# A change to a kernel

A Trainium2 kernel in Tile. Each change is traced through the code before it is run; then its result is given, and at the end why.

## The inputs

From the reference program:

~~~python
D_MODEL = 1024
BATCH = 1
SEQ = 1024
DEPTH = 1
DEC_BATCH = 8
DEC_SEQ = 4
PAST_LEN = 1024
PAGE_SIZE = 128
N_HEADS = 8
HEAD_DIM = 64
ATT_WIDTH = N_HEADS * HEAD_DIM
CONV_WIDTH = 512
CONV_K = 31
FFN_HIDDEN = -(-8 * D_MODEL // (3 * 256)) * 256
Q_BLOCK = 128
FORGET_BIAS = 7.0
EPS = 1e-6
NEG_INF = -1e30
Q_OFF = 0
K_OFF = Q_OFF + ATT_WIDTH
V_OFF = K_OFF + ATT_WIDTH
F_OFF = V_OFF + ATT_WIDTH
GLU_OFF = F_OFF + N_HEADS
GA_OFF = GLU_OFF + 2 * CONV_WIDTH
GB_OFF = GA_OFF + D_MODEL
N_IN = GB_OFF + D_MODEL
kernel_name = 'fox_conformer_gated_hybrid_step'
~~~

The reference program's inputs, by name, type and shape:

~~~text
x_prompt: float32 [1, 1024, 1024]
x_sample: float32 [8, 4, 1024]
c_prompt: float32 [1, 1024]
c_sample: float32 [8, 1024]
cache_k: float32 [1, 80, 128, 8, 64]
cache_v: float32 [1, 80, 128, 8, 64]
cache_logf: float32 [1, 80, 128, 8]
state_conv: float32 [1, 8, 30, 512]
page_table: int32 [8, 8]
rms1_g: float32 [1, 1024]
rms2_g: float32 [1, 1024]
w_ada: float32 [1, 1024, 6144]
b_ada: float32 [1, 6144]
w_in: float32 [1, 1024, 4616]
b_in: float32 [1, 4616]
dw_w: float32 [1, 31, 512]
dw_b: float32 [1, 512]
ln_g: float32 [1, 512]
ln_b: float32 [1, 512]
w_pa: float32 [1, 512, 1024]
w_pb: float32 [1, 512, 1024]
b_pb: float32 [1, 1024]
w_o: float32 [1, 1024, 1024]
w_ffn_in: float32 [1, 1024, 5632]
w_ffn_out: float32 [1, 2816, 1024]
final_g: float32 [1024]
~~~

## The kernel

This version passes the check below.

~~~python
from contextlib import ExitStack
import numpy as np
import concourse.bass as bass
import concourse.tile as tile
from concourse import mybir
from concourse._compat import with_exitstack
F32 = mybir.dt.float32
F32R = mybir.dt.float32r
I32 = mybir.dt.int32
AF = mybir.ActivationFunctionType
OP = mybir.AluOpType
PSUM = bass.MemoryType.PSUM
DRAM = bass.MemoryType.DRAM
P = 128
D = 1024
NP = 1024
DB, DT = 8, 4
NS = DB * DT
T = NP + NS
H, HD = 8, 64
CW, KC = 512, 31
KL = KC - 1
FF = 2816
NPG = 8
NPHYS = 80
KD = D // P
HT = FF // P
EPS = 1e-6
NEG = -1e30
TP = 7
CH = ((0, 384), (384, 384), (768, 288))
ONPOOL = ((1, 3, 5, 7), (1, 3, 5, 7), (1, 4, 6))
ENDS = ((656, 400), (0, 400), (400, 256))
UW = KL + NP + DB * (KL + DT)
V_RMS1, V_RMS2, V_FIN, V_BPB = 0, 8, 16, 24
V_DWB, V_LNG, V_LNB = 32, 36, 40
V_BQ, V_BK, V_BA, V_BB, V_BGA, V_BGB = 44, 48, 52, 56, 60, 68
V_ADA, V_DW = 76, 124
V_N = V_DW + 4 * KC
C_ID, C_ONE, C_MASK, C_SEL, C_BT, C_BSEL, C_TJ, C_HM, C_NM, C_BM, C_TR = (
    0, 128, 256, 384, 640, 672, 928, 932, 940, 944, 960)
C_N = 964
def _consts():
    c = np.zeros((P, C_N), np.float32)
    c[:, C_ID:C_ID + P] = np.eye(P)
    c[:, C_ONE:C_ONE + P] = 1.0
    i = np.arange(P)
    c[:, C_MASK:C_MASK + P] = np.where(i[None, :] > i[:, None], -NEG, 0.0)
    hp, bb, h2, t = i // 32, i // 8 % 4, i // 4 % 2, i % 4
    for g in range(2):
        b, h = 4 * g + bb, 2 * hp + h2
        c[b * 8 + h, C_SEL + g * P + i] = 1.0
        for j in range(4):
            c[b * 4 + j, C_BSEL + g * P + i] = 1.0
        c[i, C_BM + g * 8 + b] = 1.0
    r = np.arange(NS)
    c[:NS, C_BT:C_BT + NS] = (r[:, None] // 4 == r[None, :] // 4) & (r[:, None] <= r[None, :])
    c[r, C_TJ + r % 4] = 1.0
    c[i, C_HM + 2 * hp + h2] = 1.0
    c[:, C_NM:C_NM + 4] = np.where(np.arange(4)[None, :] > t[:, None], NEG, 0.0)
    c[i, C_TR + t] = 1.0
    return c
@with_exitstack
def hybrid_step(ctx, tc, xT, cT, vec, bvf, con, stT, ptab, ptabr, kcT, vc, lfc, w_ada, w_in, w_vfa, w_vfb,
                w_pa, w_pb, w_o, w_fi, w_fo, yT, kT, vO, vsO, lfO, ucp, ucs):
    nc = tc.nc
    pe, act, dve, pool, sp = nc.tensor, nc.scalar, nc.vector, nc.gpsimd, nc.sync
    def mkpool(**kw):
        return tc.alloc_tile_pool(reuse_waits="tile", **kw)
    cst = mkpool(name="cst", bufs=1)
    wp = mkpool(name="wp", bufs=1)
    ap = mkpool(name="ap", bufs=1)
    dram = ctx.enter_context(tc.tile_pool(name="dram", bufs=1, space=DRAM))
    psp = ctx.enter_context(tc.tile_pool(name="psp", bufs=1, space=PSUM))
    mm_tags = ["mm"]
    def ps_mm():
        mm_tags.append(mm_tags.pop(0))
        return psp.tile([P, 512], F32, name="mm", tag=mm_tags[-1], bufs=2)
    def ps_s():
        return psp.tile([P, 512], F32, name="pss", tag="S", bufs=2)
    def ps_tr():
        return psp.tile([P, 512], F32, name="ptr", tag="tr", bufs=2)
    st_tags = ["st"]
    def ps_st():
        st_tags.append(st_tags.pop(0))
        return psp.tile([P, 512], F32, name="pst", tag=st_tags[-1], bufs=1)
    def ps_pv():
        return psp.tile([P, 512], F32, name="ppv", tag="pv", bufs=1)
    def ev(pool_, tag, bufs, shape=(P, 384)):
        return pool_.tile(list(shape), F32, name=tag, tag=tag, bufs=bufs)
    C = cst.tile([P, C_N], F32, name="con")
    V = cst.tile([P, V_N], F32, name="vec")
    cTt = cst.tile([P, KD, 32], F32, name="cT")
    mod = cst.tile([P, 48, 9], F32, name="mod")
    gP = cst.tile([P, 2, KD], F32, name="gP")
    gS = cst.tile([P, 2, KD, DB], F32, name="gS")
    ident = C[:, C_ID:C_ID + P]
    ones = C[:, C_ONE:C_ONE + P]
    sm = mkpool(name="sm", bufs=1)
    x0 = mkpool(name="x0", bufs=1)
    xt = []
    sp.dma_start(cTt, cT.rearrange("p (k r) -> p k r", k=KD))
    in_order = tc.keep_in_program_order
    def load_x(c):
        o, n = CH[c]
        t = x0.tile([P, KD, n], F32, name=f"x{c}")
        in_order(sp.dma_start(t, xT[:, KD * o:KD * (o + n)].rearrange("p (k n) -> p k n", k=KD)))
        xt.append(t)
    act.activation(cTt, cTt, AF.Silu)
    wap = mkpool(name="wap", bufs=1, side="right")
    def ada(i, pl, tag, bufs, psum):
        ps = psum()
        for k in range(KD):
            w = pl.tile([P, KD, P], F32, name="wa", tag=tag, bufs=bufs).rearrange("p a b -> p (a b)")
            d = sp.dma_start(w, w_ada[k * P:(k + 1) * P, i * 1024:(i + 1) * 1024])
            if i < 2:
                in_order(d)
            for g in range(4):
                pe.matmul(ps[32 * g:32 * g + 32, :256], cTt[:, k, :], w[:, g * 256:(g + 1) * 256],
                          start=(k == 0), stop=(k == KD - 1))
        s = ev(wp, "gev", 4)
        act.copy(s[:, :256], ps[:, :256])
        pt = psum()
        for q in range(2):
            pe.transpose(pt[:, q * P:(q + 1) * P], s[:, q * P:(q + 1) * P], ident)
        src = pt[:, :256].rearrange("p (q g r) -> p g q r", q=2, g=4)[:, :, :, 0:9]
        b = V[:, V_ADA + i * 8:V_ADA + i * 8 + 8].rearrange("p (g q) -> p g q", g=4)
        dve.tensor_tensor(mod[:, i * 8:(i + 1) * 8, :].rearrange("p (g q) r -> p g q r", g=4),
                          src, b.unsqueeze(3).broadcast_to([P, 4, 2, 9]), OP.add)
    def gains(i, vcol, sc):
        g = V[:, vcol:vcol + KD]
        dve.scalar_tensor_tensor(gP[:, i, :], mod[:, sc:sc + KD, 0], 1.0, g, op0=OP.add, op1=OP.mult)
        dve.scalar_tensor_tensor(gS[:, i, :, :], mod[:, sc:sc + KD, 1:9], 1.0,
                                 g.unsqueeze(2).broadcast_to([P, KD, DB]), op0=OP.add, op1=OP.mult)
    def rstd(s, n, denom):
        nb = -(-n // P)
        nf = n // P
        v = sm.tile([P, 4], F32, name="rv", tag="rv", bufs=2)
        if n % P:
            pool.memset(v, 1.0)
        ps = ps_st()
        for b in range(nb):
            m = min(P, n - b * P)
            pe.matmul(ps[:m, b:b + 1], s[:, b * P:b * P + m], ones[:, 0:1], start=True, stop=True)
        dve.tensor_scalar(v[:, :nf], ps[:, :nf], 1.0 / denom, EPS, OP.mult, OP.add)
        if n % P:
            dve.tensor_scalar(v[:n % P, nf:nb], ps[:n % P, nf:nb], 1.0 / denom, EPS, OP.mult, OP.add)
        v = v[:, :nb]
        y = sm.tile([P, 4], F32, name="ry", tag="ry", bufs=2)[:, :nb]
        t = sm.tile([P, 4], F32, name="rt", tag="rt", bufs=2)[:, :nb]
        dve.tensor_scalar(t.bitcast(I32), v.bitcast(I32), 1, None, OP.logical_shift_right)
        dve.tensor_scalar(y.bitcast(I32), t.bitcast(I32), -1.0, float(0x5F3759DF), OP.mult, OP.add)
        for _ in range(3):
            dve.tensor_tensor(t, y, y, OP.mult)
            dve.scalar_tensor_tensor(t, t, -0.5, v, op0=OP.mult, op1=OP.mult)
            dve.scalar_tensor_tensor(y, t, 1.5, y, op0=OP.add, op1=OP.mult)
        dg = sm.tile([P, 400], F32, name="dg", tag="dg", bufs=1)
        pr = ps_st()
        for b in range(nb):
            m = min(P, n - b * P)
            dve.tensor_scalar(dg[:m, b * P:b * P + m], ident[:m, :m], y[:m, b:b + 1], None, OP.mult)
            pe.matmul(pr[:, b * P:b * P + m], ones[:m, :], dg[:m, b * P:b * P + m], start=True, stop=True)
        return pr
    def sumsq(tiles, n, eng=dve):
        s = sm.tile([P, 400], F32, name="ssum", tag="ssum", bufs=2)
        for i, t in enumerate(tiles):
            if i == 0:
                act.activation(s[:, :n], t, AF.Square)
            else:
                q = ev(sm, "sq", 2, (P, 400))
                act.activation(q[:, :n], t, AF.Square)
                eng.tensor_tensor(s[:, :n], s[:, :n], q[:, :n], OP.add)
        return s
    A = {}
    def act_tiles(c):
        n = CH[c][1]
        return (ap.tile([P, KD, n], F32R, name=f"ah{c}", tag=f"ah{c}", bufs=1),
                ap.tile([P, KD, n], F32R, name=f"al{c}", tag=f"al{c}", bufs=1))
    def modulate(c, x, pr, i, sh, pl, eng):
        o, n = CH[c]
        npr = min(n, NP - o)
        ah, al = A[c] = act_tiles(c)
        for k in range(KD):
            t = ev(pl, "mt", 3)
            dve.scalar_tensor_tensor(t[:, :npr], x[:, k, :npr], gP[:, i, k:k + 1], pr[:, :npr],
                                     op0=OP.mult, op1=OP.mult)
            m = mod[:, sh + k, 0:1]
            if k % 2 and eng is not dve:
                eng.tensor_scalar(t[:, :npr], t[:, :npr], m, None, OP.add)
                act.copy(ah[:, k, :npr], t[:, :npr])
                eng.tensor_tensor(al[:, k, :npr], t[:, :npr], ah[:, k, :npr].bitcast(F32), OP.subtract)
            else:
                act.activation(ah[:, k, :npr], t[:, :npr], AF.Identity, bias=m)
                dve.scalar_tensor_tensor(al[:, k, :npr], t[:, :npr], m, ah[:, k, :npr].bitcast(F32),
                                         op0=OP.add, op1=OP.subtract)
        if n > npr:
            t = ev(pl, "ms", 1, (P, KD, DB, DT))
            tf = t.rearrange("p k b t -> p k (b t)")
            dve.tensor_tensor(t, x[:, :, npr:n].rearrange("p k (b t) -> p k b t", t=DT),
                              gS[:, i, :, :].unsqueeze(3).broadcast_to([P, KD, DB, DT]), OP.mult)
            dve.tensor_tensor(tf, tf, pr[:, npr:n].unsqueeze(1).broadcast_to([P, KD, NS]), OP.mult)
            dve.tensor_tensor(t, t, mod[:, sh:sh + KD, 1:9].unsqueeze(3).broadcast_to([P, KD, DB, DT]),
                              OP.add)
            act.copy(ah[:, :, npr:n], tf)
            dve.tensor_tensor(al[:, :, npr:n], tf, ah[:, :, npr:n].bitcast(F32), OP.subtract)
    def normalise(c):
        n = CH[c][1]
        x = xt[c]
        pr = rstd(sumsq([x[:, k, :] for k in range(KD)], n), n, D)
        for k in range(KD):
            dve.tensor_tensor(x[:, k, :], x[:, k, :], pr[:, :n], OP.mult)
    def scale_normal(c):
        x = xt[c]
        for k in range(KD):
            dve.tensor_scalar(x[:, k, :], x[:, k, :], gP[:, 0, k:k + 1], None, OP.mult)
    def shift_normal(c):
        x = xt[c]
        ah, al = A[c] = act_tiles(c)
        for k in range(KD):
            sh = mod[:, k, 0:1]
            act.activation(ah[:, k, :], x[:, k, :], AF.Identity, bias=sh)
            dve.scalar_tensor_tensor(al[:, k, :], x[:, k, :], sh, ah[:, k, :].bitcast(F32),
                                     op0=OP.add, op1=OP.subtract)
    def split_w(src, nk, eng=dve, pl=wp, tags=("wh", "wl"), bufs=2, q=sp, pinned=False):
        raw = wp.tile([P, KD, P], F32, name="wr", tag="wr", bufs=3)
        wh = pl.tile([P, KD, P], F32R, name="wh", tag=tags[0], bufs=bufs)
        wl = pl.tile([P, KD, P], F32R, name="wl", tag=tags[1], bufs=bufs)
        d = q.dma_start(raw[:, :nk, :], src.rearrange("p (k n) -> p k n", n=P))
        if pinned:
            in_order(d)
        act.copy(wh[:, :nk, :], raw[:, :nk, :])
        eng.tensor_tensor(wl[:, :nk, :], raw[:, :nk, :], wh[:, :nk, :].bitcast(F32), OP.subtract)
        return wh, wl
    def split_ahead(*args, **kw):
        with tc.high_priority():
            return split_w(*args, **kw)
    def mm3(ps, w, k, nk, xh, xl, n):
        wh, wl = w
        pe.matmul(ps[:, :n], wh[:, k, :], xh, start=(k == 0), stop=False)
        pe.matmul(ps[:, :n], wh[:, k, :], xl, start=False, stop=False)
        pe.matmul(ps[:, :n], wl[:, k, :], xh, start=False, stop=(k == nk - 1))
    def gemm(ps, w, xs, nk, n):
        for k in range(nk):
            mm3(ps, w, k, nk, *xs(k), n)
    def gemm_a(w, c, ps=None):
        ps = ps_mm() if ps is None else ps
        ah, al = A[c]
        gemm(ps, w, lambda k: (ah[:, k, :], al[:, k, :]), KD, CH[c][1])
        return ps
    def w_in_tile(i, eng=dve, q=sp):
        return split_ahead(w_in[i], KD, eng, q=q)
    w0p = mkpool(name="w0p", bufs=1)
    load_x(0)
    in_order(sp.dma_start(C[:, :C_MASK], con[:, :C_MASK]))
    in_order(sp.dma_start(V, vec))
    normalise(0)
    ada(1, wap, "wa", 6, ps_tr)
    gains(0, V_RMS1, 8)
    scale_normal(0)
    first = []
    def first_w(i, eng, *where):
        first.append(split_w(w_in[(0, 4, 1, 5)[i]], KD, eng, *where, pinned=True))
    first_w(0, dve, w0p, ("wh0", "wl0"))
    ada(0, wap, "wa", 6, ps_tr)
    first_w(1, dve, w0p, ("wh0", "wl0"))
    wap.release()
    shift_normal(0)
    load_x(1)
    first_w(2, pool)
    first_w(3, pool)
    load_x(2)
    sp.dma_start(C[:, C_MASK:], con[:, C_MASK:])
    for c in (1, 2):
        n = CH[c][1]
        x = xt[c]
        pr = rstd(sumsq([x[:, k, :] for k in range(KD)], n, (dve, pool)[c - 1]), n, D)
        modulate(c, x, pr, 0, 0, w0p, pool)
    qp = None
    qkD = [[[dram.tile([P, NP], F32, name=f"qkD{p}{w}{r}") for r in range(2)] for w in range(2)] for p in range(4)]
    def qk_out(p, what, c, ps):
        o, n = CH[c]
        npr = min(n, NP - o)
        t = ev(wp, "gev", 4)
        hi = qp.tile([P, 384], F32R, name="qkh", tag="qkh", bufs=3)
        lo = qp.tile([P, 384], F32R, name="qkl", tag="qkl", bufs=3)
        if what == 0:
            act.activation(t[:, :n], ps[:, :n], AF.Identity, bias=bq8[:, p:p + 1], scale=HD ** -0.5)
        else:
            act.activation(t[:, :n], ps[:, :n], AF.Identity, bias=V[:, V_BK + p:V_BK + p + 1])
            act.dma_start(kT[p, :, o:o + n], t[:, :n])
        if what == 0:
            act.activation(hi[:, :npr], t[:, :npr], AF.Copy, scale=-1.0)
            dve.scalar_tensor_tensor(lo[:, :npr], t[:, :npr], -1.0, hi[:, :npr].bitcast(F32),
                                     op0=OP.mult, op1=OP.subtract)
        else:
            act.copy(hi[:, :npr], t[:, :npr])
            dve.tensor_tensor(lo[:, :npr], t[:, :npr], hi[:, :npr].bitcast(F32), OP.subtract)
        act.dma_start(qkD[p][what][0][:, o:o + npr], hi[:, :npr].bitcast(F32))
        act.dma_start(qkD[p][what][1][:, o:o + npr], lo[:, :npr].bitcast(F32))
        if c == 2:
            pool.tensor_copy((qs, ks)[what][:, p, :], t[:, n - NS:n])
    qs = cst.tile([P, 4, NS], F32, name="qs")
    ks = cst.tile([P, 4, NS], F32, name="ks")
    bq8 = cst.tile([P, 4], F32, name="bq8")
    dve.tensor_scalar(bq8, V[:, V_BQ:V_BQ + 4], HD ** -0.5, None, OP.mult)
    qp = mkpool(name="qp", bufs=1)
    for c in range(3):
        for i, w in enumerate(first):
            qk_out(i // 2, i % 2, c, gemm_a(w, c))
    qp.release()
    w0p.release()
    x0.release()
    rrp = mkpool(name="rrp", bufs=1, side="right")
    lfp = mkpool(name="lfp", bufs=1, side="right")
    tabr = lfp.tile([DB * NPG, 1], I32, name="tabr")
    sp.dma_start(tabr, ptabr)
    L = lfp.tile([64, NPG, P], F32, name="L")
    Lg = lfp.tile([64, H * P], F32, name="Lg")
    pool.indirect_dma_start(out=Lg, out_offset=None, in_=lfc,
                            in_offset=bass.IndirectOffsetOnAxis(ap=tabr[:, :1], axis=0))
    lfD = dram.tile([DB, NPG, H, P], F32, name="lfD")
    act.dma_start(lfD.rearrange("b j h s -> (b j) (h s)"), Lg)
    for b in range(DB):
        act.dma_start(L[b * H:(b + 1) * H, :, :], lfD[b].rearrange("j h s -> h j s"))
    RR = rrp.tile([64, NP + 1], F32, name="RR")
    pool.memset(RR[:, 0:1], 0.0)
    Lf = L.rearrange("p j s -> p (j s)")
    dve.tensor_tensor_scan(RR[:, 1:], Lf, Lf, 0.0, OP.add, OP.bypass)
    lfp.release()
    big = mkpool(name="big", bufs=1, side="right")
    ap2 = mkpool(name="ap2", bufs=1)
    Vs = ap2.tile([NS, CW], F32, name="Vs")
    lgf = ap2.tile([P, 9, H], F32, name="lgf")
    fz = ap2.tile([P, 9, H], F32, name="fz")
    Cq = ap2.tile([P, 8, H], F32, name="Cq")
    acD = [dram.tile([P, T], F32, name=f"acD{ct}") for ct in range(4)]
    cvD = [dram.tile([P, T], F32, name=f"cvD{ct}") for ct in range(4)]
    oD = [dram.tile([P, T], F32, name=f"oD{p}") for p in range(4)]
    vD = [dram.tile([P, 8, 2, P], F32, name=f"vD{p}") for p in range(4)]
    qp = mkpool(name="qp2", bufs=1)
    for p in range(2, 4):
        for what in range(2):
            w = w_in_tile(4 * what + p)
            for c in range(3):
                qk_out(p, what, c, gemm_a(w, c))
    qp.release()
    gD = {}
    def gate_steps(i, *wq):
        which, j = divmod(i, KD)
        w = w_in_tile(16 + i, *wq)
        for c in range(3):
            n = CH[c][1]
            ps = ps_mm()
            ah, al = A[c]
            for k in range(KD):
                mm3(ps, w, k, KD, ah[:, k, :], al[:, k, :], n)
                if k < KD - 1:
                    yield
            t = ev(wp, "gev", 4)
            vcol = (V_BGA, V_BGB)[which] + j
            act.activation(t[:, :n], ps[:, :n], AF.Identity, bias=V[:, vcol:vcol + 1])
            gD[which, j, c] = dram.tile([P, n], F32, name=f"gD{which}_{j}_{c}")
            act.dma_start(gD[which, j, c], t[:, :n])
            yield
    def gate(i, *wq):
        for _ in gate_steps(i, *wq):
            pass
    def glu(ct):
        u = cvp.tile([P, UW], F32, name="u", tag="u", bufs=2)
        us = u[:, KL + NP:].rearrange("p (b i) -> p b i", b=DB)
        pool.memset(u[:, 0:KL], 0.0)
        sp.dma_start(us[:, :, 0:KL], stT[ct].rearrange("p (b i) -> p b i", b=DB))
        wb = w_in_tile(12 + ct, pool, pool)
        sg = []
        for c in range(3):
            n = CH[c][1]
            ps = gemm_a(wb, c)
            t = ev(cvp, "sg", 4)
            act.activation(t[:, :n], ps[:, :n], AF.Sigmoid, bias=V[:, V_BB + ct:V_BB + ct + 1])
            sg.append(t)
        wa = w_in_tile(8 + ct, pool, pool)
        for c in range(3):
            o, n = CH[c]
            npr = min(n, NP - o)
            ps = gemm_a(wa, c)
            ba = V[:, V_BA + ct:V_BA + ct + 1]
            dve.scalar_tensor_tensor(u[:, KL + o:KL + o + npr], ps[:, :npr], ba, sg[c][:, :npr],
                                     op0=OP.add, op1=OP.mult)
            if n > npr:
                dve.scalar_tensor_tensor(us[:, :, KL:], ps[:, npr:n].rearrange("p (b t) -> p b t", t=DT), ba,
                                         sg[c][:, npr:n].rearrange("p (b t) -> p b t", t=DT),
                                         op0=OP.add, op1=OP.mult)
        act.dma_start(ucp[ct], u[:, NP:NP + KL])
        act.dma_start(ucs[ct].rearrange("p (b i) -> p b i", b=DB), us[:, :, DT:])
        with tc.high_priority(offset=-3000):
            a = cvp.tile([P, T], F32, name="acc", tag="acc", bufs=2)
            b = V[:, V_DWB + ct:V_DWB + ct + 1]
            wv = V[:, V_DW + ct * KC:V_DW + (ct + 1) * KC]
            dve.tensor_scalar(a[:, :NP], u[:, 0:NP], wv[:, 0:1], b, OP.mult, OP.add)
            a2 = cvp.tile([P, NP], F32, name="acc2", tag="acc2", bufs=1)
            for o in (0, 512):
                for j in range(KC - TP, KC):
                    t = a2[:, o:o + 512]
                    if j > KC - TP:
                        t = cvp.tile([P, 512], F32, name="tap", tag="tap", bufs=2)
                    act.activation(t, u[:, j + o:j + o + 512], AF.Copy, scale=wv[:, j:j + 1])
                    if j > KC - TP:
                        pool.tensor_tensor(a2[:, o:o + 512], a2[:, o:o + 512], t, OP.add)
            for j in range(1, KC - TP):
                dve.scalar_tensor_tensor(a[:, :NP], u[:, j:j + NP], wv[:, j:j + 1], a[:, :NP],
                                         op0=OP.mult, op1=OP.add)
            dve.tensor_tensor(a[:, :NP], a[:, :NP], a2, OP.add)
            pr = cvp.tile([P, DB, KC], F32, name="cpr", tag="cpr", bufs=2)
            as_ = a[:, NP:].rearrange("p (b t) -> p b t", t=DT)
            for t in range(DT):
                pool.tensor_tensor(pr, us[:, :, t:t + KC], wv.unsqueeze(1).broadcast_to([P, DB, KC]), OP.mult)
                dve.tensor_reduce(as_[:, :, t], pr, mybir.AxisListType.X, OP.add)
            dve.tensor_scalar(a[:, NP:], a[:, NP:], b, None, OP.add)
        act.dma_start(acD[ct], a)
    vfb = big.tile([P, 520], F32, name="vfb", tag="mrow", bufs=1)
    sp.dma_start(vfb, bvf.broadcast_to([P, 520]))
    pool.memset(fz, 0.0)
    for half, (src, w0, nw) in enumerate(((w_vfa, 0, 256), (w_vfb, 256, 264))):
        raw = big.tile([P, KD, nw], F32, name="vr", tag="big", bufs=4)
        sp.dma_start(raw, src.rearrange("p (k n) -> p k n", k=KD))
        wh = big.tile([P, KD, nw], F32R, name="vh", tag="big", bufs=4)
        wl = big.tile([P, KD, nw], F32R, name="vl", tag="big", bufs=4)
        with tc.high_priority():
            act.copy(wh, raw)
            dve.tensor_tensor(wl, raw, wh.bitcast(F32), OP.subtract)
        for i in range(9):
            c, b = i // 3, i % 3
            m = P if i < 8 else NS
            ah, al = A[c]
            ps = ps_mm()
            for k in range(KD):
                th, tl = ah[:, k, b * P:b * P + m], al[:, k, b * P:b * P + m]
                pe.matmul(ps[:m, :nw], th, wh[:, k, :], start=(k == 0), stop=False)
                pe.matmul(ps[:m, :nw], th, wl[:, k, :], start=False, stop=False)
                pe.matmul(ps[:m, :nw], tl, wh[:, k, :], start=False, stop=(k == KD - 1))
            dst = ev(wp, "gev", 4)[:, :256] if i < 8 else Vs[:, w0:w0 + 256]
            dve.tensor_tensor(dst, ps[:m, :256], vfb[:m, w0:w0 + 256], OP.add)
            if i < 8:
                act.dma_start(vO[:, i * CW + w0:i * CW + w0 + 256], dst)
                vs_ = dst.rearrange("p (a h d) -> p a h d", a=2, h=2)
                vh = big.tile([P, 2, 2, P], F32R, name="vhl", tag="vhl", bufs=2)
                act.copy(vh[:, :, :, 0:HD], vs_)
                dve.tensor_tensor(vh[:, :, :, HD:P], vs_, vh[:, :, :, 0:HD].bitcast(F32), OP.subtract)
                for p in range(2):
                    act.dma_start(vD[2 * half + p][:, i, :, :], vh[:, p, :, :].bitcast(F32))
            if half:
                dve.tensor_tensor(fz[:m, i, :], ps[:m, 256:264], vfb[:m, 512:520], OP.add)
    act.dma_start(vsO, Vs)
    fl = fz.rearrange("p i h -> p (i h)")
    lo = lgf.rearrange("p i h -> p (i h)")
    e = sm.tile([P, 72], F32, name="lge")
    d = sm.tile([P, 72], F32, name="lgd")
    s2 = sm.tile([P, 72], F32, name="lgs")
    dve.scalar_tensor_tensor(e, fl, -1.0, fl, op0=OP.mult, op1=OP.min)
    act.activation(e, e, AF.Exp)
    dve.tensor_scalar(d, e, 2.0, None, OP.add)
    dve.reciprocal(d, d)
    dve.tensor_tensor(e, e, d, OP.mult)
    dve.tensor_tensor(s2, e, e, OP.mult)
    dve.tensor_scalar(d, s2, 1.0 / 17, None, OP.mult)
    for i in range(7, 0, -1):
        dve.scalar_tensor_tensor(d, d, 1.0 / (2 * i + 1), s2, op0=OP.add, op1=OP.mult)
    dve.scalar_tensor_tensor(d, d, 1.0, e, op0=OP.add, op1=OP.mult)
    dve.tensor_scalar(lo, fl, 0.0, None, OP.min)
    dve.scalar_tensor_tensor(lo, d, -2.0, lo, op0=OP.mult, op1=OP.add)
    act.dma_start(lfO, lo)
    big.release()
    cvp = mkpool(name="cvp", bufs=1)
    glu(0)
    dcp = mkpool(name="dcp", bufs=1, side="right")
    tab = dcp.tile([1, DB * NPG], I32, name="tab")
    sp.dma_start(tab, ptab)
    rows = dcp.tile([P, NP], F32, name="rows", tag="L", bufs=1)
    for q in range(2):
        pt = ps_tr()
        for i in range(4):
            pe.transpose(pt[:H, i * P:(i + 1) * P], lgf[:, 4 * q + i, :], ident)
        act.copy(rows[:H, q * 512:(q + 1) * 512], pt[:H, :])
    crow = dcp.tile([P, NP + DT], F32, name="crow", tag="dt", bufs=1)[:, :NP]
    dve.tensor_tensor_scan(crow[:H, :], rows[:H, :], rows[:H, :], 0.0, OP.add, OP.bypass)
    cD = dram.tile([H, NP], F32, name="cD")
    act.dma_start(cD, crow[:H, :])
    pt = ps_tr()
    for i in range(8):
        pe.transpose(pt[:, i * H:(i + 1) * H], crow[:H, i * P:(i + 1) * P], ident[:H, :H])
    dve.tensor_copy(Cq, pt[:, :8 * H].rearrange("p (i h) -> p i h", h=H))
    def load_page(eng, dst, src, b, j):
        i = b * NPG + NPG - 1 - j
        ins = nc.cur_bb.bb.instructions
        n0 = len(ins)
        r = eng.value_load(tab[0:1, i:i + 1], min_val=0, max_val=NPHYS - 1)
        eng.dma_start(dst, src[bass.ds(r, 1), :, :].rearrange("o p n -> (o p) n"))
        for x in nc.cur_bb.bb.instructions[n0:]:
            tc.stamp_issue_order_token(x, f"pages{eng is pool}")
    def load_k(b, half):
        t = dcp.tile([P, 4, 4, P], F32, name="kt", tag="kv", bufs=4)
        for j in range(4):
            load_page(sp, t[:, j, :, :].rearrange("p a s -> p (a s)"), kcT, b, 4 * half + j)
        return t
    def load_v(g, j):
        t = dcp.tile([P, 4, CW], F32, name="vt", tag="kv", bufs=4)
        for bb in range(4):
            load_page(sp, t[:, bb, :], vc, 4 * g + bb, j)
        return t
    Q4 = dcp.tile([P, 2, 4, 4, 32], F32, name="Q4")
    pool.memset(Q4, 0.0)
    for bb in range(4):
        for h2 in range(2):
            sl = slice(64 * h2, 64 * h2 + 64)
            o = bb * 8 + h2 * 4
            pool.tensor_copy(Q4[sl, :, :, bb, o:o + 4].rearrange("p g a t -> p a g t"),
                             qs[sl, :, :].rearrange("p a (g b t) -> p a g b t", g=2, t=DT)[:, :, :, bb, :])
    pc = ps_pv()
    pe.matmul(pc[:NS, :H], C[:NS, C_BT:C_BT + NS], lgf[:NS, 8, :], start=True, stop=True)
    cn = dcp.tile([NS, H], F32, name="cn")
    dve.tensor_copy(cn, pc[:NS, :H])
    cx = dcp.tile([NS, DT, H], F32, name="cx")
    dve.tensor_tensor(cx, cn.unsqueeze(1).broadcast_to([NS, DT, H]),
                      C[:NS, C_TJ:C_TJ + 4].unsqueeze(2).broadcast_to([NS, DT, H]), OP.mult)
    def decode_group(g):
        pc = ps_pv()
        pe.matmul(pc[:, :DT * H], C[:NS, C_BSEL + g * P:C_BSEL + (g + 1) * P], cx.rearrange("p t h -> p (t h)"),
                  start=True, stop=True)
        w4 = dcp.tile([P, DT, H], F32, name="w4", tag="w4", bufs=1)
        dve.tensor_tensor(w4, pc[:, :DT * H].rearrange("p (t h) -> p t h", h=H),
                          C[:, C_HM:C_HM + H].unsqueeze(1).broadcast_to([P, DT, H]), OP.mult)
        cn4 = dcp.tile([P, DT], F32, name="cn4", tag="cn4", bufs=1)
        dve.tensor_reduce(cn4, w4, mybir.AxisListType.X, OP.add)
        ct = dcp.tile([P, 2 * DT], F32, name="ct", tag="ct", bufs=1)
        dve.tensor_tensor(ct[:, :DT], cn4, C[:, C_TR:C_TR + 4], OP.mult)
        cr = sm.tile([P, 4], F32, name="cr", tag="st", bufs=6)
        dve.tensor_reduce(cr[:, 0:1], ct[:, :DT], mybir.AxisListType.X, OP.add)
        dve.tensor_tensor(ct[:, DT:], C[:, C_NM:C_NM + 4], cn4, OP.subtract)
        sel = C[:64, C_SEL + g * P:C_SEL + (g + 1) * P]
        pss = [ps_s(), ps_s()]
        psn = ps_pv()
        for half in range(2):
            pe.matmul(pss[half], sel, RR[:, half * 512:half * 512 + 512], start=True, stop=False,
                      skip_group_check=True)
        for bb in range(4):
            b = 4 * g + bb
            for half in range(2):
                kt = load_k(b, half)
                for hp in range(4):
                    pe.matmul(pss[half][32 * hp:32 * hp + 32, :], Q4[:, g, hp, bb, :],
                              kt[:, :, hp, :], start=False, stop=(bb == 3),
                              skip_group_check=True)
            for hp in range(4):
                pe.matmul(psn[32 * hp:32 * hp + 32, 0:DT], Q4[:, g, hp, bb, :], ks[:, hp, b * DT:(b + 1) * DT],
                          start=(bb == 0), stop=(bb == 3))
        t = dcp.tile([P, NP + DT], F32, name="dt", tag="dt", bufs=1)
        for half in range(2):
            dve.tensor_scalar(t[:, half * 512:half * 512 + 512], pss[half], cr[:, 0:1], None, OP.add)
        dve.scalar_tensor_tensor(t[:, NP:], psn[:, 0:DT], cr[:, 0:1], ct[:, DT:], op0=OP.add, op1=OP.add)
        dve.tensor_reduce(cr[:, 1:2], t, mybir.AxisListType.X, OP.max)
        dve.tensor_scalar(cr[:, 1:2], cr[:, 1:2], -1.0, None, OP.mult)
        act.activation(t, t, AF.Exp, bias=cr[:, 1:2], accum_out=cr[:, 2:3])
        dve.reciprocal(cr[:, 3:4], cr[:, 2:3])
        dve.tensor_scalar(t, t, cr[:, 3:4], None, OP.mult)
        def by_seq(x):
            return x.rearrange("p (b a r) -> p a b r", a=4, b=4)
        pT = dcp.tile([P, NPG, P], F32, name="pT", tag="L", bufs=1)
        for half in range(2):
            pt = ps_tr()
            for j in range(4):
                pe.transpose(pt[:, j * P:(j + 1) * P], t[:, (4 * half + j) * P:(4 * half + j + 1) * P], ident)
            for j in range(4):
                (act.copy, dve.tensor_copy)[j % 2](by_seq(pT[:, 4 * half + j, :]),
                                                   pt[:, j * P:(j + 1) * P].rearrange("p (a b r) -> p a b r", a=4, b=4))
        pn = dcp.tile([P, DB, DT], F32, name="pn", tag="pn", bufs=1)
        dve.tensor_tensor(pn, t[:, NP:].unsqueeze(1).broadcast_to([P, DB, DT]),
                          C[:, C_BM + g * 8:C_BM + g * 8 + 8].unsqueeze(2).broadcast_to([P, DB, DT]), OP.mult)
        ptn = ps_tr()
        pe.transpose(ptn[:NS, :P], pn.rearrange("p b t -> p (b t)"), ident)
        pTn = dcp.tile([NS, P], F32, name="pTn", tag="pTn", bufs=1)
        act.copy(by_seq(pTn), ptn[:NS, :P].rearrange("p (a b r) -> p a b r", a=4, b=4))
        po = ps_pv()
        for j in range(-1, NPG):
            v = load_v(g, j) if j >= 0 else None
            for bb in range(4):
                cols = slice(32 * bb, 32 * bb + 32)
                pe.matmul(po[cols, :], pT[:, j, cols] if v else pTn[:, cols], v[:, bb, :] if v else Vs,
                          start=(j < 0), stop=(j == NPG - 1))
        od = dcp.tile([P, CW], F32, name="od", tag="dt", bufs=1)
        act.copy(od, po)
        pt = ps_tr()
        for hp in range(4):
            pe.transpose(pt[:, hp * P:(hp + 1) * P], od[:, hp * P:(hp + 1) * P], ident)
        os_ = dcp.tile([P, 4, 4, DT], F32, name="os", tag="os", bufs=1)
        for hp in range(4):
            blk = pt[:, hp * P:(hp + 1) * P].rearrange("p (b h t) -> p b h t", b=4, h=H)
            for h2 in range(2):
                sl = slice(64 * h2, 64 * h2 + 64)
                dve.tensor_copy(os_[sl, hp, :, :], blk[sl, :, 2 * hp + h2, :])
            act.dma_start(oD[hp][:, NP + g * 16:NP + g * 16 + 16], os_[:, hp, :, :].rearrange("p b t -> p (b t)"))
    for g in range(2):
        decode_group(g)
    glu(1)
    gate(15, pool, pool)
    glu(2)
    gate(14, pool, pool)
    gate(13, pool, pool)
    glu(3)
    for i in (12, 11, 10):
        gate(i, pool, pool)
    cvp.release()
    dcp.release()
    rrp.release()
    def conv_ln(c):
        o, n = CH[c]
        xc = []
        for ct in range(4):
            t = ev(atp, "xc", 4)[:, :n]
            sp.dma_start(t, acD[ct][:, o:o + n])
            xc.append(t)
        s = sm.tile([P, 400], F32, name="lnsum", tag="ssum", bufs=2)
        pool.tensor_tensor(s[:, :n], xc[0], xc[1], OP.add)
        for ct in (2, 3):
            pool.tensor_tensor(s[:, :n], s[:, :n], xc[ct], OP.add)
        dve.tensor_scalar(s[:, :n], s[:, :n], 1.0 / CW, None, OP.mult)
        pm = ps_st()
        pe.matmul(pm[:, :n], ones, s[:, :n], start=True, stop=True)
        for ct in range(4):
            dve.tensor_tensor(xc[ct], xc[ct], pm[:, :n], OP.subtract)
        pr = rstd(sumsq(xc, n, pool), n, CW)
        for ct in range(4):
            g = V[:, V_LNG + ct:V_LNG + ct + 1]
            b = V[:, V_LNB + ct:V_LNB + ct + 1]
            dve.scalar_tensor_tensor(xc[ct], xc[ct], g, pr[:, :n], op0=OP.mult, op1=OP.mult)
            t = ev(sm, "sq", 2, (P, 400))
            act.activation(t[:, :n], xc[ct], AF.Sigmoid, bias=b)
            dve.scalar_tensor_tensor(xc[ct], xc[ct], b, t[:, :n], op0=OP.add, op1=OP.mult)
            act.dma_start(cvD[ct][:, o:o + n], xc[ct])
    identr = ap2.tile([P, P], F32R, name="identr")
    maskr = ap2.tile([P, P], F32R, name="maskr")
    act.copy(identr, ident)
    act.copy(maskr, C[:, C_MASK:C_MASK + P])
    atp = mkpool(name="atp", bufs=1)
    atl = mkpool(name="atl", bufs=1, side="right")
    def ptile(c2):
        if c2 > 1:
            return atp.tile([P, NP], F32, name="px", tag="px", bufs=4)
        return atp.tile([P, 512], F32, name="py", tag="py", bufs=4)
    def softmax_rows(h, i, t, ck, q, k, kl):
        sl = slice(64 * (h % 2), 64 * (h % 2) + 64)
        n = P * (i + 1)
        m = sm.tile([P, 4], F32, name="mx", tag="mx", bufs=6)
        prev = 3e38
        qb = slice(i * P, (i + 1) * P)
        for nm, s0 in enumerate(range(0, n, 512)):
            w = min(512, n - s0)
            ps = ps_s()
            pe.matmul(ps[:, :w], q[:, qb], k[:, s0:s0 + w], start=True, stop=False)
            if s0 + w == n:
                pe.matmul(ps[:, w - P:w], identr, maskr, start=False, stop=False)
            pe.matmul(ps[:, :w], q[sl, qb], kl[sl, s0:s0 + w], start=False, stop=True)
            dve.tensor_tensor_reduce(out=t[:, s0:s0 + w], in0=ps[:, :w], in1=ck[:, s0:s0 + w], scale=1.0, scalar=prev,
                                     op0=OP.add, op1=OP.min, accum_out=m[:, nm:nm + 1])
            prev = m[:, nm:nm + 1]
        cq = Cq[:, i, h:h + 1]
        st = sm.tile([P, 4], F32, name="st", tag="st", bufs=6)
        dve.scalar_tensor_tensor(st[:, 1:2], prev, cq, cq, op0=OP.subtract, op1=OP.add)
        act.activation(t[:, :n], t[:, :n], AF.Exp, bias=st[:, 1:2], scale=-1.0, accum_out=st[:, 2:3])
        dve.reciprocal(st[:, 3:4], st[:, 2:3])
        if h % 2 and i % 2:
            act.activation(t[:, :n], t[:, :n], AF.Copy, scale=st[:, 3:4])
        else:
            dve.tensor_scalar(t[:, :n], t[:, :n], st[:, 3:4], None, OP.mult)
        return t
    heads = {}
    def load_head(h):
        p, h2 = divmod(h, 2)
        qd, kd = qkD[p]
        sl = slice(64 * h2, 64 * h2 + 64)
        def head_tile(name, dt=F32R):
            return atl.tile([P, NP], dt, name=name, tag=f"{name}{h2}", bufs=1)
        q, k, kl = head_tile("q2"), head_tile("k2"), head_tile("kl")
        ck, vh = head_tile("ck", F32), head_tile("vh").rearrange("p (b n) -> p b n", n=P)
        for r in range(2):
            sp.dma_start(q[64 * r:64 * r + 64, :].bitcast(F32), qd[r ^ h2][sl, :])
            sp.dma_start(k[64 * r:64 * r + 64, :].bitcast(F32), kd[0][sl, :])
        sp.dma_start(kl[sl, :].bitcast(F32), kd[1][sl, :])
        sp.dma_start(ck, cD[h:h + 1, :].broadcast_to([P, NP]))
        sp.dma_start(vh.bitcast(F32), vD[p][:, :, h2, :])
        heads[h] = (q, k, kl, ck, vh)
    def scores(h, c2):
        q, k, kl, ck, _ = heads[h]
        return [softmax_rows(h, 2 * c2 + i, ptile(c2), ck, q, k, kl) for i in range(2)]
    def weighted(h, c2, pr):
        p, h2 = divmod(h, 2)
        vh = heads[h][4]
        po = ps_pv()
        def turn(kb2):
            pt = ps_tr()
            th = atp.tile([P, 512], F32R, name="pth", tag="pth", bufs=3)
            tl = atp.tile([P, 512], F32R, name="ptl", tag="ptl", bufs=3)
            slots = [(0, 0, 0), (0, 1, P)] + ([(1, 1, 2 * P)] if kb2 == c2 else [(1, 0, 2 * P), (1, 1, 3 * P)])
            for kb, i, off in slots:
                kk = (2 * kb2 + kb) * P
                pe.transpose(pt[:, off:off + P], pr[i][:, kk:kk + P], ident)
            w = P * len(slots)
            act.copy(th[:, :w], pt[:, :w])
            dve.tensor_tensor(tl[:, :w], pt[:, :w], th[:, :w].bitcast(F32), OP.subtract)
            return th, tl
        def times_v(kb2, th, tl):
            last = kb2 == c2
            for kb in range(2):
                lhs = vh[:, 2 * kb2 + kb, :]
                cols = slice(P, 256) if last and kb else slice(0, 256)
                src = slice(256, 256 + (cols.stop - cols.start)) if kb else slice(0, 256)
                pe.matmul(po[:, cols], lhs, th[:, src], start=(kb2 == 0 and kb == 0), stop=False)
                pe.matmul(po[:, cols], lhs, tl[:, src], start=False, stop=(last and kb == 1))
        held = []
        for kb2 in range(c2 + 1):
            held.append((kb2, *turn(kb2)))
            if len(held) > 1:
                times_v(*held.pop(0))
        times_v(*held[0])
        half = ev(atp, "half", 1, (64, 256))
        ot = ev(atp, "ot", 2, (64, 256))
        act.copy(half, po[64:128, :256])
        dve.tensor_tensor(ot, po[0:64, :256], half, OP.add)
        act.dma_start(oD[p][64 * h2:64 * h2 + 64, c2 * 256:(c2 + 1) * 256], ot)
    units = [(h, c2) for h in range(H) for c2 in (3, 1, 2, 0)]
    ready = []
    load_head(0)
    load_head(1)
    for n, u in enumerate(units):
        ready.append((*u, scores(*u)))
        if n in (0, 8, 16):
            conv_ln(n // 8)
        if len(ready) > 2:
            weighted(*ready.pop(0))
        if n % 4 == 1 and 4 < n < 28:
            load_head(n // 4 + 1)
    for x in ready:
        weighted(*x)
    for i in range(9, -1, -1):
        gate(i, pool, sp)
        if 4 <= i < 8:
            ada(9 - i, wp, "wr", 3, ps_mm)
    gains(1, V_RMS2, 32)
    atl.release()
    atp.release()
    ap2.release()
    mm_tags += ["S", "tr"]
    st_tags.append("pv")
    lt = mkpool(name="lt", bufs=1)
    X = lt.tile([P, KD, T], F32, name="X")
    ykp = mkpool(name="ykp", bufs=1)
    def split_act(src):
        r = []
        for k in range(4):
            raw = ykp.tile([P, T], F32, name="yr", tag="yr", bufs=2)
            sp.dma_start(raw, src[k])
            hi = ykp.tile([P, T], F32R, name="yh", tag="yh", bufs=5)
            lo = ykp.tile([P, T], F32R, name="yl", tag="yl", bufs=5)
            act.copy(hi, raw)
            dve.tensor_tensor(lo, raw, hi.bitcast(F32), OP.subtract)
            r.append((hi, lo))
        return r
    def branch(which, src, w_p, out):
        xs = split_act(src)
        for j in range(KD):
            w = split_ahead(w_p[j], 4, pool)
            for c in range(3):
                o, n = CH[c]
                zg = ev(wp, "gev", 4)
                sp.dma_start(zg[:, :n], gD[which, j, c])
                act.activation(zg[:, :n], zg[:, :n], AF.Sigmoid)
                ps = ps_mm()
                gemm(ps, w, lambda k: (xs[k][0][:, o:o + n], xs[k][1][:, o:o + n]), 4, n)
                out(j, c, ps, zg)
    def out_b(j, c, ps, zg):
        o, n = CH[c]
        dve.scalar_tensor_tensor(X[:, j, o:o + n], ps[:, :n], V[:, V_BPB + j:V_BPB + j + 1], zg[:, :n],
                                 op0=OP.add, op1=OP.mult)
    def out_a(j, c, ps, zg):
        o, n = CH[c]
        if j == 0:
            A[c] = act_tiles(c)
        ah, al = A[c]
        dve.tensor_tensor(zg[:, :n], ps[:, :n], zg[:, :n], OP.mult)
        dve.tensor_tensor(zg[:, :n], zg[:, :n], X[:, j, o:o + n], OP.add)
        act.copy(ah[:, j, :], zg[:, :n])
        dve.tensor_tensor(al[:, j, :], zg[:, :n], ah[:, j, :].bitcast(F32), OP.subtract)
    branch(1, cvD, w_pb, out_b)
    branch(0, oD, w_pa, out_a)
    ykp.release()
    lt2 = mkpool(name="lt2", bufs=1)
    def residual(dst, ps, j, o, n, md, src):
        npr = min(n, NP - o)
        dve.scalar_tensor_tensor(dst[:, :npr], ps[:, :npr], mod[:, md + j, 0:1], src[:, :npr],
                                 op0=OP.mult, op1=OP.add)
        if n > npr:
            t = sm.tile([P, NS], F32, name="rs", tag="rs", bufs=2)
            dve.tensor_tensor(t.rearrange("p (b t) -> p b t", t=DT),
                              ps[:, npr:n].rearrange("p (b t) -> p b t", t=DT),
                              mod[:, md + j, 1:9].unsqueeze(2).broadcast_to([P, DB, DT]), OP.mult)
            dve.tensor_tensor(dst[:, npr:n], src[:, npr:n], t, OP.add)
    def sq_add(s, j, x, n, eng=dve):
        if j == 0:
            act.activation(s[:, :n], x, AF.Square)
        else:
            q = ev(sm, "sq", 2, (P, 400))
            act.activation(q[:, :n], x, AF.Square)
            eng.tensor_tensor(s[:, :n], s[:, :n], q[:, :n], OP.add)
    for c in range(3):
        o, n = CH[c]
        s = sm.tile([P, 400], F32, name="s1", tag="ssum", bufs=2)
        for j in range(KD):
            w = split_ahead(w_o[j], KD, dve, lt2, ("wh3", "wl3"), 3)
            xr = ev(lt2, "xr", 3)
            sp.dma_start(xr[:, :n], xT[:, KD * o + j * n:KD * o + (j + 1) * n])
            ps = gemm_a(w, c)
            residual(X[:, j, o:o + n], ps, j, o, n, 16, xr)
            sq_add(s, j, X[:, j, o:o + n], n)
        pr = rstd(s, n, D)
        modulate(c, X[:, :, o:o + n], pr, 1, 24, lt2, dve)
    lt2.release()
    fp = mkpool(name="fp", bufs=1)
    groups, g0 = [], 0
    for n in (4, 4, 4, 4, 3, 3):
        groups.append((g0, n))
        g0 += n
    ff = []
    def hidden(t, order):
        fh = fp.tile([P, T], F32R, name="fh", tag="fh", bufs=6)
        fl = fp.tile([P, T], F32R, name="fl", tag="fl", bufs=6)
        ff.append((fh, fl))
        w = [split_ahead(w_fi[r * HT + t], KD) for r in range(2)]
        sg = {}
        for r, c in order:
            o, n = CH[c]
            ps = gemm_a(w[r], c)
            if r == 0:
                sg[c] = ev(wp, "gev", 4)
                act.activation(sg[c][:, :n], ps[:, :n], AF.Silu)
            else:
                q = sg[c]
                dve.tensor_tensor(q[:, :n], ps[:, :n], q[:, :n], OP.mult)
                act.copy(fh[:, o:o + n], q[:, :n])
                dve.tensor_tensor(fl[:, o:o + n], q[:, :n], fh[:, o:o + n].bitcast(F32), OP.subtract)
    def ffn_out(j, w, o, n):
        ps = ps_mm()
        gemm(ps, w, lambda k: (ff[k][0][:, o:o + n], ff[k][1][:, o:o + n]), len(ff), n)
        residual(X[:, j, o:o + n], ps, j, o, n, 40, X[:, j, o:o + n])
    for g0, ng in groups[:-1]:
        ff.clear()
        for t in range(g0, g0 + ng):
            hidden(t, [(r, c) for r in range(2) for c in range(3)] if t else
                   [(0, 0), (0, 1), (1, 0), (1, 1), (0, 2), (1, 2)])
        for j in range(KD):
            w = split_ahead(w_fo[j][:, g0 * P:(g0 + ng) * P], ng)
            for o, n in CH:
                ffn_out(j, w, o, n)
    g0, ng = groups[-1]
    ff.clear()
    for t in range(g0, g0 + ng):
        hidden(t, [(r, c) for r in range(2) for c in range(3)])
    woh = ap.tile([P, KD, ng, P], F32R, name="woh", tag="ah0", bufs=1)
    wol = ap.tile([P, KD, ng, P], F32R, name="wol", tag="al0", bufs=1)
    for j in range(KD):
        raw = wp.tile([P, KD, P], F32, name="wr", tag="wr", bufs=3)
        sp.dma_start(raw[:, :ng, :], w_fo[j][:, g0 * P:(g0 + ng) * P].rearrange("p (k n) -> p k n", n=P))
        act.copy(woh[:, j, :, :], raw[:, :ng, :])
        dve.tensor_tensor(wol[:, j, :, :], raw[:, :ng, :], woh[:, j, :, :].bitcast(F32), OP.subtract)
    for e, (o, n) in enumerate(ENDS):
        s = sm.tile([P, 400], F32, name="s2", tag="ssum", bufs=2)
        for j in range(KD):
            ffn_out(j, (woh[:, j, :, :], wol[:, j, :, :]), o, n)
            xj = X[:, j, o:o + n]
            sq_add(s, j, xj, n, dve if e == 2 else pool)
            act.activation(xj, xj, AF.Copy, scale=V[:, V_FIN + j:V_FIN + j + 1])
        with tc.high_priority():
            pr = rstd(s, n, D)
        prs = ap.tile([P, KD * CH[1 + e // 2][1]], F32, name="prs", tag=("ah1", "al1", "ah2")[e], bufs=1)
        act.copy(prs[:, :n], pr[:, :n])
        yc = yT[:, KD * o:KD * (o + n)].rearrange("p (k n) -> p k n", k=KD)
        for half in range(2):
            for j in range(4 * half, 4 * half + 4):
                xj = X[:, j, o:o + n]
                if j in ONPOOL[e]:
                    pool.tensor_tensor(xj, xj, prs[:, :n], OP.mult)
                else:
                    dve.tensor_tensor(xj, xj, pr[:, :n], OP.mult)
            ks_ = slice(4 * half, 4 * half + 4)
            sp.dma_start(yc[:, ks_, :], X[:, ks_, o:o + n])
    fp.release()
    lt.release()
    sm.release()
    ap.release()
    wp.release()
    cst.release()
def _tiles(w, cols=P):
    k, n = w.shape
    return np.ascontiguousarray(w.reshape(k // P, P, n // cols, cols).transpose(2, 1, 0, 3)).reshape(
        n // cols, P, -1)
def _cols(v):
    return v.reshape(-1, P).T
def _layout(i):
    x = np.concatenate([i["x_prompt"].reshape(NP, D), i["x_sample"].reshape(NS, D)])
    xk = x.T.reshape(KD, P, T)
    xT = np.concatenate([xk[:, :, o:o + n].transpose(1, 0, 2).reshape(P, -1) for o, n in CH], 1)
    c = np.concatenate([i["c_prompt"], i["c_sample"], np.zeros((23, D), np.float32)])
    w_in, b_in = i["w_in"][0], i["b_in"][0]
    vec = np.concatenate(
        [_cols(v) for v in (i["rms1_g"][0], i["rms2_g"][0], i["final_g"], i["b_pb"][0], i["dw_b"][0], i["ln_g"][0],
                            i["ln_b"][0], b_in[:1024], b_in[1544:], i["b_ada"][0])] +
        [i["dw_w"][0].T.reshape(4, P, KC).transpose(1, 0, 2).reshape(P, -1)], 1)
    kc = i["cache_k"][0].reshape(NPHYS, P, 4, P)[:, ::-1]
    return dict(
        xT=xT, cT=c.T.reshape(KD, P, 32).transpose(1, 0, 2).reshape(P, -1), vec=vec,
        bvf=b_in[None, 1024:1544], con=_consts(),
        stT=i["state_conv"][0].transpose(2, 0, 1).reshape(4, P, DB * KL),
        ptab=i["page_table"].reshape(1, -1), ptabr=i["page_table"][:, ::-1].reshape(-1, 1),
        kcT=kc.transpose(0, 3, 2, 1).reshape(NPHYS, P, CW),
        vc=i["cache_v"][0].reshape(NPHYS, P, CW)[:, ::-1],
        lfc=i["cache_logf"][0][:, ::-1].transpose(0, 2, 1).reshape(NPHYS, H * P),
        w_ada=i["w_ada"][0],
        w_in=_tiles(np.concatenate([w_in[:, :1024], w_in[:, 1544:]], 1)),
        w_vfa=_tiles(w_in[:, 1024:1280], 256)[0], w_vfb=_tiles(w_in[:, 1280:1544], 264)[0],
        w_pa=_tiles(i["w_pa"][0]), w_pb=_tiles(i["w_pb"][0]), w_o=_tiles(i["w_o"][0]),
        w_fi=_tiles(i["w_ffn_in"][0]), w_fo=_tiles(i["w_ffn_out"][0]))
_OUTS = dict(yT=(P, KD * T), kT=(4, P, T), vO=(P, 8 * CW), vsO=(NS, CW), lfO=(P, 9 * H),
             ucp=(4, P, KL), ucs=(4, P, DB * KL))
def _unlayout(r):
    y = np.empty((D, T), np.float32)
    for o, n in ENDS:
        y[:, o:o + n] = r["yT"][:, KD * o:KD * (o + n)].reshape(P, KD, n).transpose(1, 0, 2).reshape(D, n)
    y = y.T
    k = r["kT"].reshape(CW, T).T
    v = r["vO"].reshape(P, 8, CW).transpose(1, 0, 2)
    lf = r["lfO"].reshape(P, 9, H).transpose(1, 0, 2)
    cp = r["ucp"].reshape(CW, KL).T
    cs = r["ucs"].reshape(CW, DB, KL).transpose(1, 2, 0)
    outs = (y[:NP].reshape(1, NP, D), y[NP:].reshape(DB, DT, D),
            k[:NP].reshape(1, 1, 8, P, H, HD), v.reshape(1, 1, 8, P, H, HD), lf[:8].reshape(1, 1, 8, P, H),
            cp.reshape(1, 1, KL, CW), k[NP:].reshape(1, DB, DT, H, HD), r["vsO"].reshape(1, DB, DT, H, HD),
            lf[8, :NS].reshape(1, DB, DT, H), cs.reshape(1, DB, KL, CW))
    return tuple(np.ascontiguousarray(o) for o in outs)
def kernel(**inputs):
    import concourse.bacc as bacc
    from concourse.bass_utils import run_bass_kernel_spmd
    arrays = {k: np.ascontiguousarray(v) for k, v in _layout({k: np.asarray(v) for k, v in inputs.items()}).items()}
    nc = bacc.Bacc("TRN2", target_bir_lowering=False, num_devices=1)
    aps = {n: nc.dram_tensor(n, a.shape, mybir.dt.from_np(a.dtype), kind="ExternalInput").ap()
           for n, a in arrays.items()}
    for n, shape in _OUTS.items():
        aps[n] = nc.dram_tensor(n, shape, F32, kind="ExternalOutput").ap()
    with tile.TileContext(nc, schedule_with_timeline_sim=True) as tc:
        hybrid_step(tc, **aps)
    r = run_bass_kernel_spmd(nc, [arrays], core_ids=[0])
    return _unlayout(r.results[0])
~~~

## The check

Each version is built for the chip and then run in the instruction-level simulator with its race detector on. The run must end, and the outputs must be finite and agree with the reference within bounds. A version can fail by a data race, a semaphore race, a deadlock, NaN or inf, wrong values, a read of memory that it has not written, or a refusal by the build. The simulator fills memory that was never written with NaN and refuses most reads of bytes that still belong to an earlier tile. Tile gives a tile its slot at its first write; tiles of one tag take their slots in the order in which the code first writes them, while other ready work may be reordered; a deadlock over slots is found when the kernel is built.

## Change 1, to the kernel above

~~~diff
--- before.py
+++ after.py
@@ -221,10 +221,11 @@
             act.activation(ah[:, k, :], x[:, k, :], AF.Identity, bias=sh)
             dve.scalar_tensor_tensor(al[:, k, :], x[:, k, :], sh, ah[:, k, :].bitcast(F32),
                                      op0=OP.add, op1=OP.subtract)
+    fp = None
     def split_w(src, nk, eng=dve, pl=wp, tags=("wh", "wl"), bufs=2, q=sp, pinned=False):
         raw = wp.tile([P, KD, P], F32, name="wr", tag="wr", bufs=3)
-        wh = pl.tile([P, KD, P], F32R, name="wh", tag=tags[0], bufs=bufs)
-        wl = pl.tile([P, KD, P], F32R, name="wl", tag=tags[1], bufs=bufs)
+        wh, wl = [pl.tile([P, T if pl is fp else KD * P], F32R, name=nm, tag=tg, bufs=bufs)[:, :KD * P].rearrange(
+            "p (k n) -> p k n", n=P) for nm, tg in zip(("wh", "wl"), tags)]
         d = q.dma_start(raw[:, :nk, :], src.rearrange("p (k n) -> p k n", n=P))
         if pinned:
             in_order(d)
@@ -740,7 +741,7 @@
             load_head(n // 4 + 1)
     for x in ready:
         weighted(*x)
-    for i in range(9, -1, -1):
+    for i in (9, 8, 6, 5, 4, 3, 2, 1, 0):
         gate(i, pool, sp)
         if 4 <= i < 8:
             ada(9 - i, wp, "wr", 3, ps_mm)
@@ -786,10 +787,11 @@
             A[c] = act_tiles(c)
         ah, al = A[c]
         dve.tensor_tensor(zg[:, :n], ps[:, :n], zg[:, :n], OP.mult)
-        dve.tensor_tensor(zg[:, :n], zg[:, :n], X[:, j, o:o + n], OP.add)
+        (pool if j < KD - 1 else dve).tensor_tensor(zg[:, :n], zg[:, :n], X[:, j, o:o + n], OP.add)
         act.copy(ah[:, j, :], zg[:, :n])
         dve.tensor_tensor(al[:, j, :], zg[:, :n], ah[:, j, :].bitcast(F32), OP.subtract)
     branch(1, cvD, w_pb, out_b)
+    gate(7, pool, sp)
     branch(0, oD, w_pa, out_a)
     ykp.release()
     lt2 = mkpool(name="lt2", bufs=1)
@@ -829,13 +831,13 @@
         groups.append((g0, n))
         g0 += n
     ff = []
-    def hidden(t, order):
+    def hidden(t, w=None):
         fh = fp.tile([P, T], F32R, name="fh", tag="fh", bufs=6)
         fl = fp.tile([P, T], F32R, name="fl", tag="fl", bufs=6)
         ff.append((fh, fl))
-        w = [split_ahead(w_fi[r * HT + t], KD) for r in range(2)]
+        w = w or [split_ahead(w_fi[r * HT + t], KD) for r in range(2)]
         sg = {}
-        for r, c in order:
+        def part(r, c):
             o, n = CH[c]
             ps = gemm_a(w[r], c)
             if r == 0:
@@ -846,15 +848,31 @@
                 dve.tensor_tensor(q[:, :n], ps[:, :n], q[:, :n], OP.mult)
                 act.copy(fh[:, o:o + n], q[:, :n])
                 dve.tensor_tensor(fl[:, o:o + n], q[:, :n], fh[:, o:o + n].bitcast(F32), OP.subtract)
+        return part
+    def hidden_all(t):
+        part = hidden(t)
+        for r in range(2):
+            for c in range(3):
+                part(r, c)
+    def hidden_first():
+        w = [[split_ahead(w_fi[r * HT], KD, pool) for r in range(2)]]
+        w.append([split_ahead(w_fi[r * HT + 1], KD, pool, fp, ("fh", "fl"), 6) for r in range(2)])
+        parts = [hidden(t, w[t]) for t in range(2)]
+        for cs in ((0, 1), (2,)):
+            for part in parts:
+                for r in range(2):
+                    for c in cs:
+                        part(r, c)
     def ffn_out(j, w, o, n):
         ps = ps_mm()
         gemm(ps, w, lambda k: (ff[k][0][:, o:o + n], ff[k][1][:, o:o + n]), len(ff), n)
         residual(X[:, j, o:o + n], ps, j, o, n, 40, X[:, j, o:o + n])
     for g0, ng in groups[:-1]:
         ff.clear()
-        for t in range(g0, g0 + ng):
-            hidden(t, [(r, c) for r in range(2) for c in range(3)] if t else
-                   [(0, 0), (0, 1), (1, 0), (1, 1), (0, 2), (1, 2)])
+        if g0 == 0:
+            hidden_first()
+        for t in range(g0 or 2, g0 + ng):
+            hidden_all(t)
         for j in range(KD):
             w = split_ahead(w_fo[j][:, g0 * P:(g0 + ng) * P], ng)
             for o, n in CH:
@@ -862,7 +880,7 @@
     g0, ng = groups[-1]
     ff.clear()
     for t in range(g0, g0 + ng):
-        hidden(t, [(r, c) for r in range(2) for c in range(3)])
+        hidden_all(t)
     woh = ap.tile([P, KD, ng, P], F32R, name="woh", tag="ah0", bufs=1)
     wol = ap.tile([P, KD, ng, P], F32R, name="wol", tag="al0", bufs=1)
     for j in range(KD):
~~~

### Trace

1. The diff, hunk by hunk.
 - `split_w`: `fp = None` is added. `wh` and `wl` become [P, 1024] tiles (or [P, 1056] when `pl is fp`), sliced to 1024 columns and viewed as [P, 8, 128].
 - Gate loop: `range(9, -1, -1)` becomes `(9, 8, 6, 5, 4, 3, 2, 1, 0)`. The body (`gate`, then `ada` under `if 4 <= i < 8`) is unchanged.
 - `out_a`: the add of `X` into `zg` goes to Pool for j < 7. `gate(7, pool, sp)` now stands between the two `branch` calls.
 - `hidden` returns a closure `part(r, c)` and may be given weights. `hidden_all` and `hidden_first` are new. The second hidden tile's weights use tags `fh`/`fl` of `fp`.
 - The group loop and the last group call the new functions.

2. Is `fp` usable in the closure? `fp = None` and the later `fp = mkpool(name="fp", bufs=1)` bind one variable of `hybrid_step`, which `split_w` sees when called. Before that binding `pl` is `wp`, `w0p` or `lt2`, never None, so the width is 8*128 = 1024 columns, 4096 bytes, the same as [P, KD, P]. After it, only the call with `pl=fp` takes T = 1056 columns, which equals the shape of `fh`. The view's indices `[:, :nk, :]` and `[:, k, :]` have the same strides as before. The matmul operands stay F32R, and closed means closed here.

3. The `fh`/`fl` slots, bufs=6. `hidden_first` calls `split_ahead` twice with `fp`. First writes in `fh` come from two `wh` tiles (slots 0, 1), then from hidden tiles t=0, 1 (slots 2, 3), then t=2, 3 (slots 4, 5). That is six, with `fl` the same. In the next group t=4, 5 take the slots of the weight tiles, whose last reads are the `part` matmuls of t=1, issued well before. t=6, 7 take those of hidden tiles 0 and 1, read by `ffn_out` of group 0, which precedes them. No tile waits for a later one. Does a first write come out of code order? Weights are written at `act.copy(wh...)` and `eng.tensor_tensor(wl...)`, ahead of the first `act.copy(fh...)`, and t=0's first `fh` write precedes t=1's. The slots therefore cause no cycle.

4. Work order in `hidden_first`. For chunk set (0, 1), t=0 runs (0,0), (0,1), (1,0), (1,1), then t=1 does the same; for (2,), t=0 runs (0,2), (1,2), then t=1. Each `sg[c]` is filled in r=0 before r=1 takes it. At most two `gev` tiles of one part are live against 4 slots. Group 0 then does `range(g0 or 2, 4)` = 2, 3; group 4 gives `range(4, 8)`. `ff` holds t=0, 1, 2, 3 in that order, because `hidden` appends when called. `w = w or [...]` receives a nonempty list for t=0 and 1. The indices agree.

5. Pool in `out_a`: operands are `zg` and `X`, both SBUF F32, and the PSUM operand stays on the DVE multiply. The Trainium skill's PSUM page says GpSimd cannot touch PSUM, and this operation does not. The chain from DVE multiply to Pool add to the ScalarE copy is a tracked dependence on the tile `zg`, so the changed engine leaves no unordered access.

6. `gate(7)` moved. It reads `A[c]`, at that point still the tiles from `shift_normal` and `modulate`; `out_a` replaces `A[c]` at j == 0 of branch 0, after it in the code. It writes `gD[0, 7, c]`, because `divmod(7, 8)` is (0, 7). Branch 0 reads `gD[0, 7, c]` at j=7, after the write in code. Branch 1 reads only `gD[1, j, c]`, written by i = 8..15. `ps_mm` by then rotates over "mm", "S" and "tr", all full-bank tiles. The move by itself has every producer it needs.

7. What else did iteration i=7 do? The loop body is
 `gate(i, pool, sp)`
 `if 4 <= i < 8:`
 `    ada(9 - i, wp, "wr", 3, ps_mm)`.
 Trips before: i=7 gives ada(2), i=6 gives ada(3), i=5 gives ada(4), i=4 gives ada(5). Trips now: i=9 and 8 give none; i=6 gives ada(3); i=5 gives ada(4); i=4 gives ada(5); i=3 to 0 give none. The standalone `gate(7, pool, sp)` contains no `ada`. Is ada(2) called elsewhere? The other calls are `ada(1, wap, ...)` and `ada(0, wap, ...)`. So ada(2) is never issued.

8. Which bytes does that leave? `ada(i)` writes `mod[:, i * 8:(i + 1) * 8, :]`. Calls 0, 1, 3, 4, 5 write rows 0–15 and 24–47. Rows 16–23 of `mod` have no writer: the only write to `mod` in the kernel is the `dve.tensor_tensor` inside `ada`, and no memset covers it.

9. Is row 16–23 read? The output projection calls `residual(X[:, j, o:o + n], ps, j, o, n, 16, xr)`. For j=0, c=0 it does `dve.scalar_tensor_tensor(..., mod[:, 16, 0:1], ...)`; for j=3 it reads `mod[:, 19, 0:1]`, for j=7 `mod[:, 23, 0:1]`. For c=2 it also reads `mod[:, 16 + j, 1:9]`. All are unwritten, on every schedule. By contrast `gains(1, V_RMS2, 32)` reads rows 32–39 (ada(4)), `modulate(..., 24, ...)` reads 24–31 (ada(3)), and the FFN residual reads 40–47 (ada(5)); those are written.

10. What do the bytes hold? `mod` lives in `cst`, allocated first and released last, so no earlier tile owned them. They are memory that was never written, filled with NaN. The first residual, j=0 and c=0, takes it as its per-partition scalar, and the product goes into `X`, the sum of squares and `yT`.

11. Weighing. Pool tags, slots, engine legality and the moved gate close. The lost `ada(2)` does not: the read of `mod` rows 16–23 is certain and independent of schedule. Its NaN would then spread to the output, so E is its consequence; the event met first is the read of unwritten memory. The forecast is a failure by that read.

Verdict before the run: it reads memory that it has not written, or goes out of bounds (chance of passing: 3 in 100).

### Result

The version read memory that it had not written, or went out of bounds.

~~~text
RuntimeError: Attempt to read data for sbuf tensor mod_72 (id: 9) accessed memory that's uninitialized
~~~

## Trying a fix

Steps 7 to 9 found this: `mod_72` in the message is the tile `mod`, whose rows 16–23 lost their only writer, `ada(2)`, with trip 7 of the gate loop. The `residual` call with base 16 needs those rows. Trip 8 can issue `ada(2)`, leaving `gate(7)` moved.

~~~diff
--- before.py
+++ after.py
@@ -744,4 +744,6 @@
     for i in (9, 8, 6, 5, 4, 3, 2, 1, 0):
         gate(i, pool, sp)
+        if i == 8:
+            ada(2, wp, "wr", 3, ps_mm)
         if 4 <= i < 8:
             ada(9 - i, wp, "wr", 3, ps_mm)
~~~

Calls 0 to 5 of `ada` now write all 48 rows of `mod` before the output projection. The added call uses the same `wr`, `gev` and `mm` slots as its neighbours, so no space is added. What remains is a second fault behind the first, in the moved gate, the Pool add or the weights in `fh` and `fl`; their slot order counts out without a cycle. Chance of passing: 90 in 100.

The patched version passed the check.

The pass confirms that `ada(2)` was what the failing version lacked, and the patch cures the fault: all 48 rows of `mod` now have a writer. It gives up nothing of the change and adds only the call that was lost; by the code, a call beside `gate(7, pool, sp)` would be another place (not run). The forecast's possible second fault did not show, though no run tested the moved gate, the Pool add or the new slot use alone, and the patched version was not run on a chip.

## Why change 1 failed

The rule is from the code and the check: for most reads, the slice that is read needs a writer before the read, on every schedule. Before the change, `range(9, -1, -1)` held every index that the condition on `ada` selects, so the loop wrote all the rows that the two early calls had left. By the code a chip would be harmed too: the residual would multiply by whatever bytes lie there (not run).

The trace in hindsight. Steps 7 to 9 decided it: the lost trip, the unwritten rows and their reader. One claim goes past the evidence. Step 10 says "the product goes into `X`, the sum of squares and `yT`": the simulator refused the read, so no product was formed in that run. Recounted, the rest holds: 4096 bytes for 8*128 fp32 elements, and two weight tiles plus four hidden tiles on six `fh` slots. The pass of the patched version, which keeps the new slot use, the Pool add and the moved `gate(7, pool, sp)`, supports in the check that these close, as steps 3 to 6 found.

To carry over. When an index is taken out of a loop whose body also does conditional work on that index, list which calls of the conditional work vanish, and check that every slice they wrote still has a writer before its first read.
